# A change to a kernel

A Trainium2 kernel in raw Bass. Each change is traced through the code before it is run; then its result is given, and at the end why.

## The inputs

From the reference program:

~~~python
D_MODEL = 2048
BATCH = 1
SEQ = 256
DEPTH = 1
CHUNK = 64
MIX_WIDTH = D_MODEL
GLA_HEADS = 4
GLA_DV = MIX_WIDTH // 2 // GLA_HEADS
GLA_DK = GLA_DV // 2
GLA_GATE_RANK = 16
GLA_TAU = 16.0
RET_HEADS = 4
RET_DV = MIX_WIDTH // 2 // RET_HEADS
RET_DK = RET_DV
ROPE_BASE = 10000.0
PEER_HEADS = 8
PEER_NKEYS = 128
PEER_N = PEER_NKEYS * PEER_NKEYS
PEER_QDIM = 256
PEER_TOPK = 16
PEER_TOKEN_BLOCK = 128
LN_EPS = 1e-5
DEEPNORM_ALPHA = (2 * DEPTH) ** 0.25
DEEPNORM_BETA = (8 * DEPTH) ** -0.25
PROJ_SIZES = (GLA_HEADS * GLA_DK, GLA_HEADS * GLA_DK, GLA_HEADS * GLA_DV, GLA_HEADS * GLA_DV, GLA_GATE_RANK,
              RET_HEADS * RET_DK, RET_HEADS * RET_DK, RET_HEADS * RET_DV, RET_HEADS * RET_DV)
PROJ_COLS = sum(PROJ_SIZES)
VALUE_SLOTS = (2, 7)
kernel_name = "hybrid_gla_retention_peer_block"
_drawn_inputs = setup_inputs
def setup_inputs(seed: int = 0) -> dict:
    key = jax.random.key(seed)
    ks = jax.random.split(key, 16)
    f32 = jnp.float32
    def nrm(k, shape, scale):
        return jax.random.normal(k, shape, f32) * scale
    col_scale = jnp.concatenate([jnp.full((n,), DEEPNORM_BETA if i in VALUE_SLOTS else 1.0, f32)
                                 for i, n in enumerate(PROJ_SIZES)])
    return {
        "x": nrm(ks[0], (BATCH, SEQ, D_MODEL), 1.0),
        "w_in": nrm(ks[1], (DEPTH, D_MODEL, PROJ_COLS), D_MODEL ** -0.5) * col_scale,
        "w_gla_gate_up": nrm(ks[2], (DEPTH, GLA_GATE_RANK, GLA_HEADS * GLA_DK), GLA_GATE_RANK ** -0.5),
        "b_gla_gate": nrm(ks[3], (DEPTH, GLA_HEADS * GLA_DK), 0.1),
        "gla_norm_g": 1.0 + nrm(ks[4], (DEPTH, GLA_HEADS * GLA_DV), 0.02),
        "ret_norm_g": 1.0 + nrm(ks[5], (DEPTH, RET_HEADS * RET_DV), 0.02),
        "w_out": nrm(ks[6], (DEPTH, MIX_WIDTH, D_MODEL), MIX_WIDTH ** -0.5 * DEEPNORM_BETA),
        "ln1_g": 1.0 + nrm(ks[7], (DEPTH, D_MODEL), 0.02),
        "ln1_b": nrm(ks[8], (DEPTH, D_MODEL), 0.02),
        "w_peer_q": nrm(ks[9], (DEPTH, D_MODEL, PEER_HEADS * PEER_QDIM), D_MODEL ** -0.5),
        "peer_subkeys": nrm(ks[10], (DEPTH, PEER_HEADS, 2, PEER_NKEYS, PEER_QDIM // 2), (PEER_QDIM // 2) ** -0.5),
        "peer_u": nrm(ks[11], (DEPTH, PEER_N, D_MODEL), D_MODEL ** -0.5),
        "peer_v": nrm(ks[12], (DEPTH, PEER_N, D_MODEL), DEEPNORM_BETA),
        "ln2_g": 1.0 + nrm(ks[13], (DEPTH, D_MODEL), 0.02),
        "ln2_b": nrm(ks[14], (DEPTH, D_MODEL), 0.02),
    }
def setup_inputs(seed=0):
    import zlib
    import numpy as np
    out = dict(_drawn_inputs(seed))
    spreads = {}
    factors = {'gla_norm_g': 3.24, 'ret_norm_g': 3.302, 'ln2_g': 2.781, 'ln2_b': 2.788}
    for name, (base, spread) in spreads.items():
        noise = np.random.default_rng([zlib.crc32(name.encode()), seed]).standard_normal(out[name].shape)
        drawn = base * np.exp(spread * noise) if base else spread * noise
        out[name] = jnp.asarray(drawn.astype(out[name].dtype))
    for name, factor in factors.items():
        out[name] = (out[name] * factor).astype(out[name].dtype)
    return out
~~~

## The kernel

This version passes the check below. Parts that the changes do not touch are left out, as marked.

~~~python
import numpy as np
from contextlib import ExitStack
import concourse.bass as bass
from concourse import mybir
F32 = mybir.dt.float32
F32R = mybir.dt.float32r
U32 = mybir.dt.uint32
ALU = mybir.AluOpType
ACT = mybir.ActivationFunctionType
AX = mybir.AxisListType
P = 128
T, D = 256, 2048
TT, KT = T // P, D // P
CH = 64
NCH = T // CH
GH, GDK, GDV = 4, 128, 256
RH, RDK, RDV = 4, 256, 256
RANK = 16
PH, NK, TOPK = 8, 128, 16
COL = 512
EPS = 1e-5
ALPHA = 2 ** 0.25
LOW = -3.0e38
# ... lines 24 to 29 stand in the diff
U_UNROLL = 72
U_TWO = 48
A_END, V_END, B_END, O_END, Q_END = 6, 10, 14, 18, 22
STEPS = 8
VRING = 8
LEAD = 3
RING, HI_RING = 8, 4
LEVELS = 6
LOG_GAMMA = np.log(1.0 - 2.0 ** (-5.0 - np.arange(RH, dtype=np.float32))).astype(np.float32)
KEEP = {"ident": P, "iota": P}
MIX = {"cos": T, "sin": T, "scan": T, "masks": (LEVELS + 1) * P, "decay": 3 * RH * P}
def constants():
    c = {}
    c["ident"] = np.eye(P, dtype=np.float32)
# ... lines 44 to 52 left out
    c["masks"] = np.concatenate([*masks, m == n], axis=1)
# ... lines 54 to 56 left out
    c["decay"] = np.concatenate([b for g in LOG_GAMMA for b in tiles(g)], axis=1)
    p = np.arange(P)
    c["tok"] = np.stack([p, p // 4 * (2 * P) + p % 4], axis=1)
    pack = lambda names: np.ascontiguousarray(np.concatenate([c[k].astype(np.float32) for k in names], axis=1))
    return pack([*KEEP, "tok"]), pack(MIX)
def build(nc, x, w_in, w_up, b_gate, gla_g, ret_g, w_out, ln1_g, ln1_b, w_q, subkeys, peer_u, peer_v,
          ln2_g, ln2_b, keep_c, mix_c, out):
    ctx = ExitStack()
    with ctx:
        sem = lambda name: ctx.enter_context(nc.semaphore(name))
        base = -(-nc.sbuf_base // 64) * 64
        K = 1024
        def at(name, off, shape, dt=F32):
            return nc.alloc_sbuf_tensor_at(name, shape, dt, offset=base + off)
        BIG, HT, WRK, CST = 0, 128 * K, 160 * K, 200 * K
        act_w = at("act_w", BIG, [P, 2, T // 4, P // 2, 4])
        xT = at("xT", HT, [P, 2, KT, T], F32R)
# ... lines 74 to 79 left out
        mixc = at("mixc", WRK, [P, sum(MIX.values())])
        x_sb = at("x_sb", WRK + 13 * K, [P, TT, D])
        o_sb = at("o_sb", WRK + 13 * K, [P, TT, D])
        gains = at("gains", BIG + 96 * K, [P, D])
# ... lines 84 to 86 left out
        wup = at("wup", WRK + 37 * K, [P, GH * GDK])
# ... lines 88 to 91 left out
        q_in = at("q_in", WRK + 29 * K, [P, 4, T])
        a_far = at("a_far", WRK + 33 * K, [P, GH, P])
        q_far = at("q_far", WRK + 35 * K, [P, GH, 4, CH])
# ... lines 95 to 99 left out
        ln1g_sb, ln1b_sb = at("ln1g_sb", BIG + 48 * K, [P, D]), at("ln1b_sb", BIG + 56 * K, [P, D])
        x_again = at("x_again", BIG + 112 * K, [P, TT, D])
        h1_rows = at("h1_rows", BIG + 112 * K, [P, TT, D])
        n_perm = at("n_perm", BIG + 80 * K, [P, TT, D])
# ... lines 104 to 116 left out
        u_raw = [at(f"u_raw{s}", off, [P, 4 * COL]) for s, off in enumerate((WRK, WRK + 8 * K, BIG + 64 * K))]
        u_t = at("u_t", WRK + 16 * K, [P, UR, 4 * P])
        u_lo = at("u_lo", WRK + 16 * K, [P, UR, 4 * P], F32R)
        u_hi = at("u_hi", WRK + 28 * K, [P, UR, 4 * P], F32R)
# ... lines 121 to 125 left out
        pick_tmp = at("pick_tmp", BIG + 112 * K, [P, 4, P])
        pick_at = at("pick_at", BIG + 114 * K, [P, 2, P], U32)
        cross_sb = [at("cross_early", CST + 2560, [P, T]), at("cross_late", CST + 6656, [P, T])]
        HALF = D // 2
        v_raw = at("v_raw", WRK, [P, VRING, HALF])
        v_lo = at("v_lo", WRK, [P, VRING, HALF], F32R)
        v_hi = at("v_hi", HT, [P, 4, HALF], F32R)
        m_hi = at("m_hi", CST + 2560, [P, 2, T], F32R)
        m_lo = at("m_lo", CST, [P, 2, T], F32R)
        v_hi4 = at("v_hi4", BIG + 32 * K, [P, 8, HALF], F32R)
        m_hi4, m_lo4 = at("m_hi4", BIG + 8 * K, [P, 4, T], F32R), at("m_lo4", BIG + 12 * K, [P, 4, T], F32R)
        v_late_raw = at("v_late_raw", HT + 16 * K, [P, 4, HALF])
        v_late_lo = at("v_late_lo", HT + 16 * K, [P, 4, HALF], F32R)
        h1_again = at("h1_again", BIG + 16 * K, [P, TT, D])
# ... lines 140 to 146 stand in the diff
        NEAR = P * (P // 2) * P
        act_dram = nc.dram_tensor("act_dram", [2 * NEAR, 1], F32, kind="Internal").ap()
        act_near = act_dram[0:NEAR].rearrange("(j n) o -> j (n o)", j=P)
        act_far = act_dram[NEAR:2 * NEAR].rearrange("(i j t) o -> i j (t o)", j=P, t=P)
        at_dram = nc.dram_tensor("at_dram", [P, 2 * P], U32, kind="Internal").ap()
        gate_dram = nc.dram_tensor("gate_dram", [P, P], F32, kind="Internal").ap()
        def cols(tensor, table, name):
            off = 0
            for k, n in table.items():
                if k == name:
                    return tensor[:, off:off + n]
                off += n
        ident = cols(keepc, KEEP, "ident")
# ... lines 160 to 168 left out
        shift = small[:, 184:186]
        gmax = small[:, 184:200]
        LOW_ROW = 32
        STACK = LOW_ROW + RANK
        wup_sb = wup[0:STACK, :]
        glrT = at("glrT", CST + 4608, [P, T])
        ps = ctx.enter_context(nc.psum_tensor("ps", [P, 8, 512], F32))
        def bank(i, n=1):
            return ps[:, i:i + n, :].rearrange("p a b -> p (a b)")
        lvl_x = bank(6, 2)
        iota_ps = bank(6)[:, 0:P]
        pick = bank(2, 2).rearrange("p (n a) -> p n a", a=TOPK)
        def tile_w(half, il):
# ... lines 182 to 187 stand in the diff
            return (4 * j + f) % UR
        keep_in, mix_in, glrw_in, wup_in = sem("keep_in"), sem("mix_in"), sem("glrw_in"), sem("wup_in")
        wup_zero, glr_half = sem("wup_zero"), sem("glr_half")
        x_in = [sem(f"x_in{i}") for i in range(4)]
        x_half, raw_half, hi_half, lo_half = sem("x_half"), sem("raw_half"), sem("hi_half"), sem("lo_half")
        raw_in = [sem(f"raw_in{i}") for i in range(RING)]
        step_free, hi_done, lo_done, acc_free = sem("step_free"), sem("hi_done"), sem("lo_done"), sem("acc_free")
        tr_done, tr_hi, tr_lo = sem("tr_done"), sem("tr_hi"), sem("tr_lo")
        glrw_hi, glrw_lo, glr_done, glrT_done, logit_done = (sem(n) for n in ("glrw_hi", "glrw_lo", "glr_done", "glrT_done", "logit_done"))
        logsig_act, b_done, decay_act, decay_d, decay_done = (sem(n) for n in ("logsig_act", "b_done", "decay_act", "decay_d", "decay_done"))
        lvl_diff, lvl_exp, lvl_ready, lvl_mm, lvl_acc = (sem(n) for n in ("lvl_diff", "lvl_exp", "lvl_ready", "lvl_mm", "lvl_acc"))
        far_sb, lvl_free, o_mm, o_norm = sem("far_sb"), sem("lvl_free"), sem("o_mm"), sem("o_norm")
        rot_done, rs_mm, ra_done, ro_mm, ro_norm = (sem(n) for n in ("rot_done", "rs_mm", "ra_done", "ro_mm", "ro_norm"))
        sig_done, stat_done, rstd_done, gains_in = (sem(n) for n in ("sig_done", "stat_done", "rstd_done", "gains_in"))
        x2_in, ln1_in, y_half, h1_out, h1_in, h1_made = (sem(n) for n in ("x2_in", "ln1_in", "y_half", "h1_out", "h1_in", "h1_made"))
        ln1_rows_in = sem("ln1_rows_in")
        n_block = sem("n_block")
        busy_rows = sem("busy_rows")
        sk_in, sk_mm, sk_sb, score_mm, score_sb = (sem(n) for n in ("sk_in", "sk_mm", "sk_sb", "score_mm", "score_sb"))
        soft_d, soft_e, ijg_done, ijg_mm, ijg_sb = (sem(n) for n in ("soft_d", "soft_e", "ijg_done", "ijg_mm", "ijg_sb"))
        u_in = [sem(f"u_in{s}") for s in range(3)]
        ut_done, uhi_done, ulo_done, uparts_free, gelu_done, gelu_free = (
            sem(n) for n in ("ut_done", "uhi_done", "ulo_done", "uparts_free", "gelu_done", "gelu_free"))
        cross_done, u_sum = sem("cross_done"), sem("u_sum")
        iota_done, ones_done, hot_done, spread_mm, spread_free = sem("iota_done"), sem("ones_done"), sem("hot_done"), sem("spread_mm"), sem("spread_free")
        v_in = [sem(f"v_in{i}") for i in range(4)]
        v_hi_done, m_hi_done, v_lo_done, v_free, sum_done = sem("v_hi_done"), sem("m_hi_done"), sem("v_lo_done"), sem("v_free"), sem("sum_done")
        tok_in, picks_done, picks_out, picks_in = sem("tok_in"), sem("picks_done"), sem("picks_out"), sem("picks_in")
        near_out, far_done = sem("near_out"), sem("far_done")
        far_out = [sem(f"far_out{s}") for s in range(2)]
        act_in = [sem(f"act_in{s}") for s in range(2)]
        row_in = [sem(f"row_in{s}") for s in range(S_CHUNK)]
        row_added = sem("row_added")
        last_in, y_done, y_pool, out_done = sem("last_in"), sem("y_done"), sem("y_pool"), sem("out_done")
        v_late, bank_read, gain_ps, shift_ps, shift_done, n_done = (sem(n) for n in ("v_late", "bank_read", "gain_ps", "shift_ps", "shift_done", "n_done"))
        ln_stat, ln_rstd = sem("ln_stat"), sem("ln_rstd")
        win = w_in[0]
        w_rows = lambda w, k: w[2 * k * P:2 * (k + 1) * P, :].rearrange("(k p) n -> p k n", p=P)
        wq_rows = w_q[0].rearrange("(q f l) n -> q l f n", q=4, f=KT)
        u_rows = peer_u[0].rearrange("(i b l) (q d) -> i q l b d", b=4, l=32, q=4)
        v_rows = peer_v[0].rearrange("(i j) d -> i j d", j=P)
        def raw_count(g):
            return 16 * (g + 1) if not isinstance(g, int) or g < O_END else 16 * O_END + 64 * (g + 1 - O_END)
        def used(g, k=STEPS - 1):
            return RING + STEPS * g + k + 1
        def freed(g):
            return g + 1 if g < A_END - 2 else g + 1 - (A_END - 2)
        block = ctx.enter_context(nc.Block())
        @block.sync
        def _(sp):
            def load_step(g, k, w, col):
                sp.wait_ge(step_free, STEPS * g + k + 1)
                sp.dma_start(raw[:, k, :].rearrange("p (k n) -> p k n", k=2), w_rows(w, k)[:, :, bass.ds(col, COL)]).then_inc(raw_in[k], 16)
# ... lines 241 to 266 left out
            for g in range(A_END, B_END):
# ... lines 268 to 276 left out
                if g == A_END + 2:
                    sp.wait_ge(lvl_acc, LEVELS)
                    sp.dma_start(gains[:, 0:D // 2], gla_g[0:1, :].to_broadcast([P, D // 2])).then_inc(gains_in, 16)
                    sp.dma_start(gains[:, D // 2:], ret_g[0:1, :].to_broadcast([P, D // 2])).then_inc(gains_in, 16)
# ... lines 281 to 284 left out
            sp.dma_start(ln1g_sb[:], ln1_g[0:1, :].to_broadcast([P, D])).then_inc(ln1_rows_in, 16)
            sp.dma_start(ln1b_sb[:], ln1_b[0:1, :].to_broadcast([P, D])).then_inc(ln1_rows_in, 16)
# ... lines 287 to 298 left out
            def load_u(i, s):
                for q in range(4):
                    sp.dma_start(u_raw[s][32 * q:32 * q + 32, :].rearrange("p (b d) -> p b d", b=4),
                                 u_rows[bass.ds(i, 1), q].rearrange("i l b d -> l (i b) d")).then_inc(u_in[s], 16)
# ... lines 303 to 314 left out
            def far_store(n, s):
                sp.wait_ge(far_done, n + 1)
                sp.dma_start(act_far[bass.ds(n, 1)].rearrange("i j t -> (i j) t"), far_act[:, s, :]).then_inc(far_out[s], 16)
# ... lines 318 to 321 left out
            with sp.Fori(P // 4 + 2, P // 2) as ii:
                for s in range(2):
                    sp.wait_ge(ut_done, ii * 8 + 4 * s - 4)
                    load_u(ii * 2 + s, s)
                    far_store(ii * 2 + s - 4 - P // 2, s)
            sp.sem_inc(v_free, VRING)
            def load_v(i, s):
                sp.dma_start(v_raw[:, 2 * s:2 * s + 2, :].rearrange("p a b -> p (a b)"), v_rows[bass.ds(i, 1)].rearrange("i j d -> j (i d)")).then_inc(v_in[s], 16)
            for s in range(2):
                sp.wait_ge(ut_done, 4 * (P - 1) + 4 * s)
                load_v(s, s)
                far_store(P // 2 - 4 + s, s)
            sp.wait_ge(uparts_free, UR + 4 * P)
            for s in range(2, 4):
                load_v(s, s)
            for s in range(2):
                far_store(P // 2 - 2 + s, s)
            sp.wait_ge(spread_mm, P - U_SPREAD)
            sp.dma_start(ln2g_sb[:], ln2_g[0:1, :].to_broadcast([P, D])).then_inc(last_in, 16)
            with sp.Fori(1, P // 8 + 1) as ii:
                for s in range(4):
                    sp.wait_ge(v_free, ii * 8 + 2 * s + 2)
                    load_v(ii * 4 + s, s)
            half_row = lambda h: slice(h * HALF, (h + 1) * HALF)
            def beside(n):
                if n < 4:
                    a, c = n // 2, half_row(n % 2)
                    sp.dma_start(h1_again[:, a, c], h1_dram[a * P:(a + 1) * P, c]).then_inc(h1_in, 16)
                elif n < 6:
                    sp.dma_start(ln2b_sb[:, half_row(n - 4)], ln2_b[0:1, half_row(n - 4)].to_broadcast([P, HALF])).then_inc(last_in, 16)
            for ii in range(P // 8 + 1, P // 8 + 3):
                for s in range(4):
                    sp.wait_ge(v_free, ii * 8 + 2 * s + 2)
                    load_v(ii * 4 + s, s)
                    beside((ii - P // 8 - 1) * 4 + s)
            with sp.Fori(P // 8 + 3, P // 4 - 2) as ii:
                for s in range(4):
                    sp.wait_ge(v_free, ii * 8 + 2 * s + 2)
                    load_v(ii * 4 + s, s)
            sp.wait_ge(row_added, P)
            for s in range(4):
                sp.wait_ge(v_free, (P // 4 - 2) * 8 + 2 * s + 2)
                load_v(P - 8 + s, s)
                if s >= 2:
                    sp.dma_start(v_late_raw[:, 2 * s - 4:2 * s - 2, :].rearrange("p a b -> p (a b)"), v_rows[P - 4 + s].rearrange("j d -> j d")).then_inc(v_late, 16)
            for s in range(2):
                sp.wait_ge(v_free, (P // 4 - 1) * 8 + 2 * s + 2)
                load_v(P - 4 + s, s)
            def store(a, b, done, n):
                c = slice(b * COL, (b + 1) * COL)
                sp.wait_ge(done, n)
                sp.dma_start(out[0, a * P:(a + 1) * P, c], h1_again[:, a, c]).then_inc(out_done, 16)
            for b in range(2):
                store(0, b, y_done, b + 1)
            for b in range(2):
                store(0, 2 + b, y_pool, b + 1)
# ... lines 378 to 392 left out
        def _(act):
# ... lines 394 to 511 left out
            def gelu(ii, j, far):
                act.wait_ge(u_sum, ii * 6 + j + 1)
                z = u_bank(j)[:, 0:T]
                if far:
# ... lines 516 to 518 left out
                act.activation(u_bank(j)[:, T:2 * T] if far else tile_w(0, ii * 6 + j), z if far else by_four(z), ACT.Gelu).then_inc(gelu_done, 1)
            def u_tile(ii, j, late=0, far=False):
# ... lines 521 to 523 left out
                gelu(ii, j - 2, far)
            def ones(n):
                act.activation(act_w[:, 1, 4 * n:4 * n + 4].rearrange("p q (a i) t -> p (q a) (i t)", i=P // 4), iota.unsqueeze(1).to_broadcast([P, 8, P]),
# ... lines 527 to 544 left out
            for i in range(U_TURN // 6 * 6, U_SPREAD + 2):
                u_tile(i // 6, i % 6, 1)
                if i == U_TURN + 1:
# ... lines 548 to 550 left out
                    act.dma_start(at_dram, pick_at[:].rearrange("p s k -> p (s k)")).then_inc(picks_out, 16)
# ... lines 552 to 557 left out
            for j in range(6):
                u_tile(U_SPREAD // 6 + 1, j, 1, far=True)
# ... lines 560 to 564 left out
            with act.Fori(U_SPREAD // 6 + 2, P // 6) as ii:
                for j in range(6):
                    u_tile(ii, j, 1, far=True)
            u_tile(P // 6, 0, 1, far=True)
            u_tile(P // 6, 1, 1, far=True)
            cross(P // 6, 0, 1)
            gelu(P // 6, 0, True)
            def v_first(s):
# ... lines 573 to 575 left out
                act.wait_ge(spread_free, P - U_SPREAD)
# ... lines 577 to 598 left out
                v_first(s)
            for s in range(2, 4):
                v_high(0, s, 0)
            with act.Fori(1, P // 8) as ii:
                for s in range(4):
                    v_high(ii, s, 0)
            act.wait_ge(gelu_free, P - U_SPREAD)
            with act.Fori(P // 8, P // 4 - 1) as ii:
                for s in range(4):
                    v_high(ii, s, 1)
            for s in range(4):
                v_high(P // 4 - 1, s, 1, last=True)
            def last_scaled(a, b, n):
                act.wait_ge(shift_done, n)
                act.activation(h1_again[:, a, b * COL:(b + 1) * COL], h1_again[:, a, b * COL:(b + 1) * COL], ACT.Identity,
                               bias=shift[:, a:a + 1], scale=rstd[:, a:a + 1]).then_inc(n_done, 1)
            act.wait_ge(last_in, 48)
            for b in range(4):
                act.wait_ge(bank_read, b + 1)
                act.activation(bank(b), ln2g_sb[:, b * COL:(b + 1) * COL], ACT.Copy).then_inc(gain_ps, 1)
            for b in (2, 3):
                last_scaled(0, b, 1)
            for b in range(3):
                act.wait_ge(bank_read, 5 + b)
                act.activation(bank(4 + b), ln2b_sb[:, b * COL:(b + 1) * COL], ACT.Copy).then_inc(shift_ps, 1)
            last_scaled(1, 3, 2)
        def stat_block(dve, y, c):
            for a in range(TT):
                dve.bn_stats(stat6[:, 4 * a + c, :], y[:, a, c * COL:(c + 1) * COL])
        def norm_apply(dve, o, gain, shift, a, done):
            dve.scalar_tensor_tensor(o, o, mv[:, a, 0:1], gain, ALU.subtract, ALU.mult)
            dve.drain()
            dve.scalar_tensor_tensor(o, o, rstd[:, a:a + 1], shift, ALU.mult, ALU.add).then_inc(done, 1)
        def part(row, f0, n):
            return row.rearrange("p (q f l) -> p q f l", q=4, f=KT)[:, :, f0:f0 + n, :]
# ... lines 634 to 639 left out
        def _(dve):
# ... lines 641 to 655 left out
            dve.tensor_tensor(glrT[0:STACK, :], bank(4)[0:STACK, 0:T], glr_x[0:STACK, :], ALU.add).then_inc(glrT_done, 1)
# ... lines 657 to 659 left out
            for h in range(GH):
                dve.tensor_scalar(k_out[:, h, :], bank(5, 2)[:, h * T:(h + 1) * T], bias4[:, h:h + 1], 0.0, ALU.add, ALU.min)
# ... lines 662 to 665 left out
            for h in range(GH):
                dve.tensor_tensor_scan(b_cum[:, h, :], mc("scan"), k_out[:, h, :], 0.0, ALU.mult, ALU.add)
# ... lines 668 to 671 left out
            dve.tensor_tensor(chunks(lvl_q), chunks(b_cum)[:, :, CH - 1:CH].to_broadcast([P, GH * NCH, CH]), chunks(b_cum), ALU.subtract).then_inc(decay_d, 1)
            gq, gk = proj_n[:, 0:4, :], proj_n[:, 4:8, :]
            dve.wait_ge(acc_free, 2 + 2)
            dve.tensor_scalar(gq, gq, float(np.float32(GDK ** -0.5)), None, ALU.mult)
# ... lines 676 to 683 left out
            dve.tensor_tensor(q_far[:, :, 1, :], q_in[:, :, 3 * CH:4 * CH], whole(2).to_broadcast([P, GH, CH]), ALU.mult)
            dve.drain()
            dve.tensor_tensor(q_far[:, :, 2:4, :].rearrange("p h c n -> p h (c n)"), q_far[:, :, 0:2, :].rearrange("p h c n -> p h (c n)"),
                              whole(1).to_broadcast([P, GH, 2 * CH]), ALU.mult).then_inc(decay_done, 1)
            dve.drain()
            masks = mc("masks").rearrange("p (l n) -> p l n", l=LEVELS + 1)
            def gather(n):
# ... lines 691 to 693 left out
                if n == 0:
                    dve.tensor_tensor(a8, s, masks[:, LEVELS:LEVELS + 1, :].to_broadcast([P, 8, P]), ALU.mult).then_inc(lvl_free, 1)
# ... lines 696 to 698 left out
                else:
                    dve.drain()
                    dve.copy_predicated(a8, masks[:, n - 1:n, :].bitcast(U32).to_broadcast([P, 8, P]), s).then_inc(lvl_acc, 1)
            cos2, sin2 = (mc(n).unsqueeze(1).to_broadcast([P, 2, T]) for n in ("cos", "sin"))
            def rotate(g):
# ... lines 704 to 714 left out
                dve.tensor_tensor(dst[:, :, 1, :], t2, rot_tmp[:, :, 1, :], ALU.add).then_inc(rot_done, 1)
            x4 = lvl_x.rearrange("p (h t) -> p h t", h=GH)
            for l in range(LEVELS):
# ... lines 718 to 722 left out
                dve.tensor_tensor(blocks(lvl_e), bb, bb[:, :, m - 1:m].to_broadcast([P, GH * T // (2 * m), 2 * m]), ALU.subtract).then_inc(lvl_diff, 1)
# ... lines 724 to 745 left out
            for h in range(GH):
# ... lines 747 to 749 left out
                dve.tensor_tensor(o_sb[:, :, c], both_heads(h), gains[:, c].unsqueeze(1).to_broadcast([P, TT, GDV]), ALU.mult).then_inc(o_norm, 1)
# ... lines 751 to 754 left out
            dve.scalar_tensor_tensor(v4, v4, EPS, mva[:, :, 0:4, 1], ALU.add, ALU.add).then_inc(stat_done, 1)
# ... lines 756 to 760 left out
            def ret_norm():
# ... lines 762 to 765 left out
                dve.tensor_scalar(pairs(var16)[:, :, 4:8], mva[:, :, 4:8, 1], EPS, None, ALU.add).then_inc(stat_done, 1)
# ... lines 767 to 794 left out
            for g in range(B_END, O_END - 1):
                c = slice((g - B_END) * COL, (g - B_END + 1) * COL)
                dve.wait_ge(step_free, used(g))
                dve.scalar_tensor_tensor(y_sb[:, :, c], x_again[:, :, c], float(ALPHA),
                                         ps[:, 2 * (g % 2):2 * (g % 2) + 2, :], ALU.mult, ALU.add).then_inc(acc_free, 1)
                dve.drain()
                stat_block(dve, y_sb, g - B_END)
            def y_last(a):
                g, c = O_END - 1, slice(3 * COL, 4 * COL)
                ins = dve.scalar_tensor_tensor(y_sb[:, a, c], x_again[:, a, c], float(ALPHA), ps[:, 2 * (g % 2) + a, :], ALU.mult, ALU.add)
# ... lines 805 to 811 left out
                dve.tensor_scalar(var16[:, a:a + 1], mv[:, a:a + 1, 1], EPS, None, ALU.add).then_inc(ln_stat, 1)
            in_perm = lambda row, f0, n: row.rearrange("p (f q l) -> p q f l", f=KT, q=4)[:, :, f0:f0 + n, :]
# ... lines 814 to 838 left out
            for a in range(TT):
                dve.tensor_tensor(h1_rows[:, a, :], h1_rows[:, a, :], ln1b_sb[:], ALU.add).then_inc(h1_made, 1)
# ... lines 841 to 853 left out
            def route_best(stage, part):
# ... lines 855 to 868 left out
                elif stage == 3:
# ... lines 870 to 873 left out
                    for n in sums:
                        h = n % PH
                        dve.tensor_tensor(cand[:, n, :].rearrange("p (a b) -> p a b", a=TOPK),
                                          v[:, h, 0, :].unsqueeze(2).to_broadcast([P, TOPK, TOPK]),
                                          v[:, h, 1, :].unsqueeze(1).to_broadcast([P, TOPK, TOPK]), ALU.add)
# ... lines 879 to 891 left out
            def route_split():
# ... lines 893 to 898 left out
                dve.tensor_tensor(tops[:], tops[:], gmax[:].unsqueeze(2).to_broadcast([P, TT * PH, TOPK]), ALU.subtract).then_inc(soft_d, 1)
                dve.tensor_copy(sel_f[:], sel_ab[:])
            def route_pick(s, a, stage, part):
# ... lines 902 to 904 left out
                if stage == 0:
                    dve.wait_ge(iota_done, 1)
                    dve.tensor_tensor(pick, iota_ps[:, 0:TOPK].unsqueeze(1).to_broadcast([P, 4 * TOPK, TOPK]),
                                      sel_f[:, s, a * PH + h0:a * PH + h0 + 4].rearrange("p n k -> p (n k)").unsqueeze(2).to_broadcast([P, 4 * TOPK, TOPK]),
                                      ALU.is_equal)
                elif stage == 1:
                    dve.tensor_tensor(p4, p4, idx_f[:, a, h0:h0 + 4, s, :].unsqueeze(2).to_broadcast([P, 4, TOPK, TOPK]), ALU.mult)
                else:
                    dve.tensor_reduce(ijg[:, s, a, h0 * TOPK:(h0 + 4) * TOPK], pick, AX.X, ALU.add).then_inc(ijg_done, 1)
            def route_gates():
                dve.wait_ge(soft_e, 1)
                dve.drain()
                dve.tensor_reduce(gmax[:], tops[:], AX.X, ALU.add)
# ... lines 918 to 920 left out
                dve.tensor_tensor(ijg[:, 2].rearrange("p a (h k) -> p (a h) k", k=TOPK), tops[:],
                                  rstd[:].unsqueeze(2).to_broadcast([P, TT * PH, TOPK]), ALU.mult).then_inc(ijg_done, 1)
# ... lines 923 to 927 left out
            def u_add(ii, j, late=0):
                dve.wait_ge(cross_done, ii * 6 + j + 1)
                z = u_bank(j)[:, 0:T]
                dve.tensor_tensor(z, z, cross_sb[late][:], ALU.add).then_inc(u_sum, 1)
            for i in range(U_TURN // 6 * 6):
                for f in range(4):
                    u_quarter(i // 6, i % 6, f, three=6 <= i < U_TWO)
                    if i > 1 and f == 2:
                        u_add(i // 6, i % 6 - 2)
                    if i < 24 and i % 3 < 2 and f % 2:
                        n = i // 3 * 2 + i % 3
                        route_best(n % 8, 4 * (f // 2) + 2 + n // 8)
                    elif U_PICK <= i and f == 1:
                        n = i - U_PICK
                        route_pick(n // 12, n // 6 % 2, n % 3, n // 3 % 2)
                if i == 24:
                    route_split()
                elif i == 30:
                    route_gates()
# ... lines 947 to 963 stand in the diff
                dve.tensor_tensor(far, far, later, ALU.mult)
                dve.drain()
                dve.tensor_tensor(pick_at[:, 0, :], far, near, ALU.add).then_inc(picks_done, 1)
            place_picks()
            with dve.Fori(U_TURN // 6, U_SPREAD // 6) as ii:
                for j in range(6):
                    for f in range(4):
                        u_quarter(ii, j, f)
                        if f == 2:
                            u_add(ii, j - 2, 1)
            for i in range(U_SPREAD // 6 * 6, U_SPREAD):
                for f in range(4):
                    u_quarter(i // 6, i % 6, f)
                    if f == 2:
                        u_add(i // 6, i % 6 - 2, 1)
            def hot_rows(q):
                if not isinstance(q, int) or q:
                    dve.wait_ge(spread_mm, q)
                dve.tensor_tensor(hot_j[:], iota.unsqueeze(1).to_broadcast([P, 4, P]),
                                  bank(4)[:, bass.ds(T + q * 4, 4)].unsqueeze(2).to_broadcast([P, 4, P]), ALU.is_equal)
            def hot_cols(q):
                for k in range(4):
                    t = bass.ds(q * 4 + k, 1)
                    ins = dve.tensor_scalar(hot_i[:, k, :], iota_ps, pick_i[:, t], bank(5)[:, t], ALU.is_equal, ALU.mult)
                ins.then_inc(hot_done, 1)
            def spread(q, r):
                dve.drain()
                dve.wait_ge(spread_mm, q + 1)
                g4 = act_w[:, :, bass.ds(q, 1)].rearrange("p h q i t -> p h (q i) t")
# ... lines 993 to 999 left out
            def u_spread_tile(ii, j, spreads=True, weighs=True):
                q = ii * 6 + j - U_SPREAD
# ... lines 1002 to 1013 left out
            for i in range(U_SPREAD, U_UNROLL):
                if i == U_SPREAD + 2:
                    dve.wait_ge(ones_done, 16)
                    dve.wait_ge(gelu_done, U_SPREAD)
                u_spread_tile(i // 6, i % 6, spreads=i > U_SPREAD + 1, weighs=i > U_SPREAD + 2)
            with dve.Fori(U_UNROLL // 6, 16) as ii:
                for j in range(6):
                    u_spread_tile(ii, j)
            dve.wait_ge(near_out, 64)
            with dve.Fori(16, P // 6) as ii:
                for j in range(6):
                    u_spread_tile(ii, j)
            for j in range(2):
                u_spread_tile(P // 6, j)
            weigh(P // 6, -1)
            spread(P - U_SPREAD - 2, 0)
            u_add(P // 6, 0, 1)
            spread(P - U_SPREAD - 1, 1)
            weigh(P // 6, 0)
# ... lines 1033 to 1039 stand in the diff
                dve.tensor_tensor(sp_w[:, k], sp_w[:, k], sp_gate[:, k], ALU.mult)
            def v_low(ii, s, half, last=False, added=()):
                vh = [v_hi4[:, 2 * s + h, :] if last else v_hi[:, 2 * (s % 2) + h, :] for h in range(2)]
                mh, ml = (m_hi4[:, s, :], m_lo4[:, s, :]) if last else (m_hi[:, s % 2, :], m_lo[:, s % 2, :])
                late = last and s >= 2
                raw_v, lo_v = ((v_late_raw if late else v_raw), (v_late_lo if late else v_lo))
                n = 2 * s - 4 if late else 2 * s
                dve.wait_ge(v_hi_done, ii * 8 + 2 * s + 1)
                dve.tensor_tensor(lo_v[:, n, :], raw_v[:, n, :], vh[0].bitcast(F32), ALU.subtract)
                for chunk, c in added:
                    row_add(chunk, c)
                dve.wait_ge(m_hi_done, ii * 4 + s + 1)
                dve.tensor_tensor(by_four(ml), tile_w(half, ii * 4 + s - P // 2 * half), by_four(mh.bitcast(F32)), ALU.subtract).then_inc(v_lo_done, 1)
                dve.wait_ge(v_hi_done, ii * 8 + 2 * s + 2)
                dve.tensor_tensor(lo_v[:, n + 1, :], raw_v[:, n + 1, :], vh[1].bitcast(F32), ALU.subtract).then_inc(v_lo_done, 1)
            v_low(0, 0, 0)
            u_add(P // 6, 1, 1)
# ... lines 1057 to 1063 stand in the diff
            def v_low_added(ii, h, half, size=S_CHUNK):
                n = ii - S_FIRST
                weights(n, h, size)
                for s in range(4):
                    v_low(ii, s, half, added=[(n, c) for c in range(size) if c * 4 // S_CHUNK == s])
            with dve.Fori(S_FIRST // 2, P // 16) as i2:
                for h in range(2):
                    v_low_added(i2 * 2 + h, h, 0)
            with dve.Fori(P // 16, (S_FIRST + S_END) // 2 - 1) as i2:
                for h in range(2):
                    v_low_added(i2 * 2 + h, h, 1)
            v_low_added(S_FIRST + S_END - 2, 0, 1)
            v_low_added(S_FIRST + S_END - 1, 1, 1, P - (S_END - 1) * S_CHUNK)
            for ii in range(S_FIRST + S_END, P // 4 - 1):
                for s in range(4):
                    v_low(ii, s, 1)
            for s in range(4):
                v_low(P // 4 - 1, s, 1, last=True)
            dve.wait_ge(h1_in, 64)
            dve.wait_ge(last_in, 48)
            def last_bank(a, b):
                c = slice(b * COL, (b + 1) * COL)
                if 4 * a + b < 7:
                    dve.wait_ge(sum_done, 4 * a + b + 1)
                ins = dve.scalar_tensor_tensor(h1_again[:, a, c], h1_again[:, a, c], float(ALPHA), bank(4 * a + b), ALU.mult, ALU.add)
                if 4 * a + b < 7:
                    ins.then_inc(bank_read, 1)
                dve.drain()
                dve.bn_stats(stat6[:, 4 * a + b, :], h1_again[:, a, c])
            def last_moments(a):
                dve.drain()
                dve.bn_aggr(mv[:, a, :], stat6[:, 4 * a:4 * a + 4, :])
                dve.drain()
                dve.tensor_scalar(var16[:, a:a + 1], mv[:, a:a + 1, 1], EPS, None, ALU.add).then_inc(ln_stat, 1)
            def last_shift(a):
                dve.wait_ge(ln_rstd, 3 + a)
                dve.scalar_tensor_tensor(shift[:, a:a + 1], mv[:, a, 0:1], -1.0, rstd[:, a:a + 1], ALU.mult, ALU.mult).then_inc(shift_done, 1)
            def last_apply(a, b):
                c = slice(b * COL, (b + 1) * COL)
                dve.wait_ge(gain_ps, b + 1)
                if a:
                    dve.wait_ge(shift_ps, b + 1)
                norm_apply(dve, h1_again[:, a, c], bank(b), bank(4 + b) if a else ln2b_sb[:, c], a, y_done)
            dve.memset(power[:], -0.5)
# ... lines 1108 to 1122 left out
        def _(pool):
# ... lines 1124 to 1149 left out
            lo_steps(O_END, range(2))
            for a in range(TT):
                ln_power(1 + a, slice(a, a + 1))
            pool.wait_ge(n_block, 10)
            lo_steps(O_END, range(2, STEPS))
            with pool.Fori(O_END + 1, Q_END) as g:
                lo_steps(g, range(STEPS))
            def u_low(ii, n):
                r = n % UR
                pool.wait_ge(uhi_done, ii * 24 + n + 1)
                pool.tensor_tensor(u_lo[:, r, :], u_t[:, r, :], u_hi[:, r, :].bitcast(F32), ALU.subtract).then_inc(ulo_done, 1)
            with pool.Fori(0, P // 6) as ii:
                for n in range(24):
# ... lines 1163 to 1169 stand in the diff
                for k in range(n * S_CHUNK, min(P, (n + 1) * S_CHUNK)):
                    pool.indirect_dma_start(sp_w[:, k:k + 1], None, act_dram, bass.IndirectOffsetOnAxis(ap=sp_at[:, 0, k:k + 1], axis=0)).then_inc(act_in[n % 2], 16)
            def row_gather(n):
                for k in range(n * S_CHUNK, min(P, (n + 1) * S_CHUNK)):
# ... lines 1174 to 1180 stand in the diff
                pool.wait_ge(far_out[s], 16 * P // 4)
            pool.dma_start(sp_at[:].rearrange("p s k -> p (s k)"), at_dram).then_inc(picks_in, 16)
            pool.dma_start(sp_gate[:], gate_dram).then_inc(picks_in, 16)
            pool.wait_ge(near_out, 64)
            pool.wait_ge(picks_in, 32)
            pool.wait_ge(uparts_free, UR + 4 * P)
            act_gather(0)
            act_gather(1)
            for n in range(S_END):
                row_gather(n)
                if n + 2 < S_END:
                    act_gather(n + 2)
            def last_rest(a, b, n):
                o, c = h1_again[:, a, b * COL:(b + 1) * COL], slice(b * COL, (b + 1) * COL)
                pool.wait_ge(n_done, n)
                pool.tensor_tensor(o, o, ln2g_sb[:, c], ALU.mult)
                pool.drain()
                pool.tensor_tensor(o, o, ln2b_sb[:, c], ALU.add).then_inc(y_pool, 1)
# ... lines 1199 to 1204 left out
        def _(pe):
# ... lines 1206 to 1331 left out
            def head_out(h, near, far, ret):
                v = [proj_v[:, a, K * ret + h * GDV:K * ret + (h + 1) * GDV] for a in range(TT)]
                o = [bank(4 + h)[:, a * GDV:(a + 1) * GDV] for a in range(TT)]
                pe.matmul(o[0], near(h, 0), v[0], start=True, stop=True)
                pe.matmul(o[1], near(h, 1), v[1], start=True, stop=False)
                return pe.matmul(o[1], far(h), v[0], start=False, stop=True)
# ... lines 1338 to 1418 left out
            def spread(q, r, first):
# ... lines 1420 to 1424 left out
                ins.then_inc(spread_mm, 1)
            def u_tile(ii, j, begun=True, spreads=False, first=False, weighed=True):
                i = ii * 6 + j
                if spreads and weighed:
                    pe.wait_ge(gelu_free, i - U_SPREAD - 2)
# ... lines 1430 to 1432 left out
                for f in range(4):
                    if spreads and f == 1:
                        spread(i - U_SPREAD, j % 2, first)
# ... lines 1436 to 1461 left out
            for i in range(U_TURN, U_SPREAD):
                u_tile(i // 6, i % 6)
            for i in range(U_SPREAD, U_UNROLL):
                u_tile(i // 6, i % 6, spreads=True, first=i < U_SPREAD + 2, weighed=i > U_SPREAD + 2)
            with pe.Fori(U_UNROLL // 6, P // 6) as ii:
                for j in range(6):
                    u_tile(ii, j, spreads=True)
            for j in range(2):
                u_tile(P // 6, j, spreads=True)
            def v_products(s, h, a, start=False, last=False, stop=False, cs=range(2)):
                t = slice(a * P, (a + 1) * P)
                mh, ml = (m_hi4[:, s, t], m_lo4[:, s, t]) if last else (m_hi[:, s % 2, t], m_lo[:, s % 2, t])
                vh = v_hi4[:, 2 * s + h, :] if last else v_hi[:, 2 * (s % 2) + h, :]
# ... lines 1475 to 1481 stand in the diff
                for a in (1, 0):
                    if a == 0:
                        pe.wait_ge(gelu_free, P - U_SPREAD)
                    for h in range(2):
                        if a:
                            pe.wait_ge(v_lo_done, h + 1)
                        ins = v_products(0, h, a, start=True)
                        if a == 0:
                            ins.then_inc(v_free, 1)
            def v_tile(i, s):
                for h in range(2):
                    pe.wait_ge(v_lo_done, 2 * i + h + 1)
                    for a in range(TT):
                        ins = v_products(s, h, a)
                    ins.then_inc(v_free, 1)
            pe.wait_ge(spread_free, P - U_SPREAD)
# ... lines 1498 to 1510 left out
_INS = ["x", "w_in", "w_gla_gate_up", "b_gla_gate", "gla_norm_g", "ret_norm_g", "w_out", "ln1_g", "ln1_b",
        "w_peer_q", "peer_subkeys", "peer_u", "peer_v", "ln2_g", "ln2_b"]
def kernel(**inputs):
# ... lines 1514 to 1522 left out
    args.append(nc.dram_tensor("out_0", (1, T, D), F32, kind="ExternalOutput").ap())
# ... lines 1524 to 1526 left out
~~~

## The check

Each version is built for the chip and then run in the instruction-level simulator with its race detector on. The run must end, and the outputs must be finite and agree with the reference within bounds. A version can fail by a data race, a semaphore race, a deadlock, NaN or inf, wrong values, a read of memory that it has not written, or a refusal by the build. The simulator fills memory that was never written with NaN and refuses most reads of bytes that still belong to an earlier tile. The race detector takes semaphore waits and drains, with what follows from them, as order. Queue order serves between TensorE's matmuls and transposes, except in the row-tile case below; on another engine it does not order a compute instruction's write after an earlier compute instruction's read, whatever the distance. It also counts as data races, when nothing orders them, two engines on one PSUM bank and 32-partition quadrant, reads included; two matmuls from different row tiles of one tiling mode into one bank and quadrant; and two Pool instructions in which different Q7 cores both read or both write the same 16 partitions, the cores being counted from each operand's start partition. A wait on an engine's compute instruction covers its earlier compute instructions. Most reads of SBUF or PSUM bytes last written under another tensor's name are refused, padding included.

## Change 1, to the kernel above

~~~diff
--- before.py
+++ after.py
@@ -24,6 +24,7 @@
 GQ, GV, GLR = 0, 1024, 3072
 RQ, RV = GLR + RANK, GLR + RANK + 2048
 U_PICK, U_TURN, U_SPREAD = 25, 51, 64
+FAR = 768
 S_CHUNK, S_FIRST = 5, 2
 S_END = -(-P // S_CHUNK)
 UR = 6
@@ -140,7 +141,7 @@
         sp_at = at("sp_at", CST + 4608, [P, 2, P], U32)
         sp_gate = at("sp_gate", CST + 5632, [P, P])
         sp_w = at("sp_w", CST + 6144, [P, P])
-        sp_rows = at("sp_rows", HT + 16 * K, [P, S_CHUNK, COL])
+        sp_rows = at("sp_rows", HT + 16 * K, [P, S_CHUNK, FAR])
         ln2g_sb = at("ln2g_sb", WRK + 32 * K, [P, D])
         ln2b_sb = at("ln2b_sb", BIG, [P, D])
         h1_dram = nc.dram_tensor("h1_dram", [T, D], F32, kind="Internal").ap()
@@ -182,6 +183,7 @@
             return act_w[:, half, :, bass.ds(il, 1), :].rearrange("p q o t -> p q (o t)")
         def by_four(row):
             return row.rearrange("p (q t) -> p q t", t=4)
+        far_sum = bank(6, 2)[:, 2 * COL - FAR:2 * COL]
         def u_bank(i):
             return bank((0, 1, 7)[i % 3])
         def slot(j, f):
@@ -947,17 +949,16 @@
             route_pick(1, 1, 2, 1)
             def place_picks():
                 i, j = ijg[:, 0, 1, :], ijg[:, 1, 1, :]
-                near, far, later, row = (pick_tmp[:, n, :] for n in range(4))
+                near, far, later = (pick_tmp[:, n, :] for n in range(3))
                 dve.wait_ge(tok_in, 16)
                 dve.drain()
                 dve.tensor_scalar(near, j, float(P * P // 2), tok[:, 1:2], ALU.mult, ALU.add)
                 dve.tensor_scalar(far, i, float(P * P), tok[:, 0:1], ALU.mult, ALU.add)
                 dve.tensor_scalar(later, i, float(P // 2), None, ALU.is_ge)
-                dve.tensor_scalar(row, j, float(D // COL), float(D // COL - 1), ALU.mult, ALU.add)
                 dve.drain()
                 dve.scalar_tensor_tensor(near, i, 4.0, near, ALU.mult, ALU.add)
                 dve.scalar_tensor_tensor(far, j, float(P), far, ALU.mult, ALU.add)
-                dve.scalar_tensor_tensor(pick_at[:, 1, :], i, float(P * D // COL), row, ALU.mult, ALU.add)
+                dve.scalar_tensor_tensor(pick_at[:, 1, :], i, float(P), j, ALU.mult, ALU.add)
                 dve.drain()
                 dve.tensor_tensor(far, far, near, ALU.subtract)
                 dve.drain()
@@ -1033,7 +1034,7 @@
             def row_add(n, c):
                 dve.drain()
                 dve.wait_ge(row_in[c], n * 16 + 16)
-                dve.scalar_tensor_tensor(bank(7), sp_rows[:, c, :], sp_w[:, bass.ds(n * S_CHUNK + c, 1)], bank(7), ALU.mult, ALU.add).then_inc(row_added, 1)
+                dve.scalar_tensor_tensor(far_sum, sp_rows[:, c, :], sp_w[:, bass.ds(n * S_CHUNK + c, 1)], far_sum, ALU.mult, ALU.add).then_inc(row_added, 1)
             def weights(n, h, size):
                 k = slice(n * S_CHUNK, n * S_CHUNK + size) if isinstance(n, int) else bass.ds(n * S_CHUNK, size)
                 dve.wait_ge(act_in[h], (n - h) * (8 * S_CHUNK) + 16 * S_CHUNK if size == S_CHUNK else (n - h) * (8 * S_CHUNK) + 16 * size)
@@ -1057,7 +1058,7 @@
             weigh(P // 6, 1)
             for s in range(1, 4):
                 v_low(0, s, 0)
-            dve.memset(bank(7), 0.0)
+            dve.memset(far_sum, 0.0)
             dve.wait_ge(picks_in, 32)
             for s in range(4):
                 v_low(1, s, 0)
@@ -1163,7 +1164,6 @@
                     u_low(ii, n)
             for n in range(8):
                 u_low(P // 6, n)
-            v_parts = peer_v[0].rearrange("e (c d) -> (e c) d", d=COL)
             def act_gather(n):
                 if n > 1:
                     pool.wait_ge(act_in[n % 2], 16 * S_CHUNK * (n // 2))
@@ -1174,7 +1174,7 @@
                     c = k % S_CHUNK
                     if n:
                         pool.wait_ge(row_added, k - S_CHUNK + 1)
-                    pool.indirect_dma_start(sp_rows[:, c, :], None, v_parts, bass.IndirectOffsetOnAxis(ap=sp_at[:, 1, k:k + 1], axis=0)).then_inc(row_in[c], 16)
+                    pool.indirect_dma_start(sp_rows[:, c, :], None, peer_v[0], bass.IndirectOffsetOnAxis(ap=sp_at[:, 1, k:k + 1], axis=0), element_offset=D - FAR).then_inc(row_in[c], 16)
             pool.wait_ge(spread_mm, P - U_SPREAD)
             pool.wait_ge(hot_done, P - U_SPREAD)
             for s in range(2):
@@ -1475,7 +1475,8 @@
                 vl = v_late_lo[:, 2 * s - 4 + h, :] if last and s >= 2 else v_lo[:, 2 * s + h, :]
                 for p, (m, v) in enumerate(((mh, vh), (mh, vl), (ml, vh))):
                     for c in cs if (a, h) != (1, 1) else (0,):
-                        ins = pe.matmul(bank(4 * a + 2 * h + c), m, v[:, c * 512:(c + 1) * 512], start=start and p == 0, stop=stop and p == 2)
+                        n = COL if (a, h) != (1, 1) else HALF - FAR
+                        ins = pe.matmul(bank(4 * a + 2 * h + c)[:, 0:n], m, v[:, c * COL:c * COL + n], start=start and p == 0, stop=stop and p == 2)
                 return ins
             def v_begin():
                 pe.wait_ge(gelu_free, P - U_SPREAD - 2)
~~~

### Trace

1. The diff, hunk by hunk.
- `FAR = 768`: new constant.
- `sp_rows` goes from [P, 5, 512] to [P, 5, 768] at `HT + 16 * K`.
- `far_sum = bank(6, 2)[:, 256:1024]`: columns 256..511 of bank 6 and all of bank 7.
- `place_picks`: `row` removed; `pick_at[:, 1, :]` becomes `i * P + j`.
- `row_add` and the `memset`: `bank(7)` becomes `far_sum`.
- `v_parts` removed; `row_gather` reads `peer_v[0]` with `element_offset=D - FAR`.
- `v_products`: for `(a, h) == (1, 1)` the matmul writes `bank(6)[:, 0:256]` instead of 512 columns.

2. Does `sp_rows` fit? 5 × 768 × 4 = 15360 bytes, from HT + 16384 to HT + 31744. HT spans 128K to 160K, which is 32768 bytes, so the tile ends 1024 bytes below WRK. `v_hi` is 4 × 1024 × 4 = 16384 bytes from HT and ends where `sp_rows` begins. `v_late_raw` covers HT + 16K to HT + 32K, and its load follows `sp.wait_ge(row_added, P)`, so the wider rows are read before they are overwritten. The newly covered bytes, HT + 26624 to HT + 31744, lie in `xT`'s region (2 × 16 × 256 × 4 = 32768 bytes). The first gather follows `pool.wait_ge(uparts_free, UR + 4 * P)`; what else may be named there in the left-out lines among 74 to 116 is not seen.

3. Is the row index right? Before: `i * (P * D // COL) + j * 4 + 3` = (128 i + j) × 4 + 3, the last 512-column part of expert 128 i + j. After: 128 i + j indexes rows of `peer_v[0]`, [16384, 2048], offset 1280. For i = j = 0 the gather reads elements 1280..2047 of row 0. For i = j = 127 it reads row 16383 up to its last element, in bounds. The removed `tensor_scalar` carried no wait or increment, and both `dve.drain()` lines remain. How the builder treats a 768-wide destination against a 2048-wide source row is not printed, and the Trainium skill does not say.

4. Do the columns tile the output? `bank(4 * a + 2 * h + c)` with a = 1, h = 1, c = 0 is bank 6, output columns 1024..1535 of tokens 128..255. n = `HALF - FAR` = 256, so TensorE fills columns 1024..1279. `far_sum` starts at bank 6 column 256, which is output column 1280, and runs 768 columns to 2047. `last_bank(1, 2)` and `last_bank(1, 3)` read banks 6 and 7 whole. Every column has exactly one producer, so the arithmetic is consistent. The matmul output of 256 fp32 lies in one bank.

5. Are the VectorE operands legal? `row_add` takes `sp_rows` from SBUF, a pointer scalar from SBUF, and one PSUM tensor input, `far_sum`, with an fp32 write. The Trainium skill, page "PSUM — Partial Sum Buffer", allows one PSUM tensor input and 4-byte writes. A two-bank operand of 768 contiguous columns has the form of `bank(5, 2)` slices. `start=True` in `v_begin` clears written-bits over bank 6, not data, and no matmul addresses columns 256..511, so the VectorE sums there keep their values.

6. Who now touches bank 6 during the v phase? Before the change TensorE wrote banks 0..6 and VectorE alone wrote bank 7. Now VectorE's `memset(far_sum, 0.0)` and 128 `row_add` calls read and write bank 6 on all 128 partitions, while `v_products(s, 1, 1)` writes bank 6 on all four quadrants for each tile i = 0..127. The same page states that two engines on one bank and quadrant collide even at disjoint columns. The check counts this as a data race. The question is whether semaphores order each pair.

7. The `memset` against tile 0's write to bank 6. In `v_begin`, a = 1, h = 1 waits `v_lo_done >= 2` and writes bank 6, with no increment since `a` is 1. Then a = 0 increments `v_free`. VectorE runs `v_low(0, 1..3, 0)` and then the `memset`. Its last wait is `v_hi_done >= 8`. Those waits lead to ScalarE's `v_high`, whose body is left out (lines 577 to 598). `v_hi` has two slots (`s % 2`), so `v_high(0, 2)` has to wait for tile 0 to be consumed. Tile 0 can therefore be ordered before the `memset`. By the same reuse `v_high(0, 3)` can order tile 1.

8. The `memset` against tiles 2 and 3. `v_low(0, 2, 0)` raises `v_lo_done` to 5 and 6, and `v_low(0, 3, 0)` to 7 and 8. `v_tile(3, 3)` waits `v_lo_done >= 2 * 3 + 1 + 1 = 8` for h = 1, then writes bank 2 or 3 for a = 0 and bank 6 for a = 1. The increment to 8 comes from the instruction before the `memset`, so the wait does not cover the `memset`. In the other direction, tile 3's h = 1 matmuls need the value 8, which the last instruction of `v_low(0, 3, 0)` produces. Between that instruction and `dve.memset(far_sum, 0.0)` no wait is printed; `dve.wait_ge(picks_in, 32)` comes after. No chain can order the matmul before the `memset`, nor the reverse. The pair is unordered on bank 6, quadrants 0..3.

9. The `row_add` calls, first trip. `S_FIRST // 2 = 1`, so i2 = 1, h = 0 gives ii = 2, n = 0. `c * 4 // 5` maps c = 0, 1 to s = 0, and c = 2, 3, 4 to s = 1, 2, 3. In `v_low(2, 0)` (tile 8) VectorE waits `v_hi_done >= 17`, then `row_add(0, 0)` with `dve.drain()` and `row_in[0] >= 16`. Tile 7's h = 1 matmuls were released by `v_lo_done = 16`. With two `v_hi` slots, `v_hi_done = 17` needs only the slot of tile 6, h = 0. `row_in[0]` comes from the Pool gather, which for n = 0 waits on nothing of tile 7. No printed line orders `row_add(0, 0)` with tile 7's write of bank 6.

10. Middle and last trips. ii = 16, n = 14, s = 1: `row_add(14, 2)` in tile 65 stands in the same relation to tile 64, released at `v_lo_done = 130`. `S_END` = 26; the last call has ii = 27, n = 25, size 128 − 125 = 3, so c = 0, 1, 2 in tiles 108 and 109, against tiles 107 and 108. `row_in[c]` there follows `row_added`, VectorE's own count, which says nothing of TensorE's current tile.

11. Semaphore counts. `row_added` still totals 25 × 5 + 3 = 128 = P. Each `row_in[c]` gets 16 per gather, one gather per row as before. The last matmul of `v_products` is still returned as `ins`, so `v_free` keeps its count. No wait value changes.

12. The `memset` against earlier users of bank 6. `iota_ps` is `bank(6)[:, 0:P]`, read by `hot_cols` on VectorE before the v phase. It occupies columns 0..127, outside `far_sum`, so its contents are untouched by the wider clear.

13. Weighing. Space, indices, column coverage and counts close. The builder's handling of `element_offset` with a 768-wide destination is unseen and is the one thing that could act earlier. The printed lines give one fault that holds on every schedule for the detector: VectorE and TensorE on bank 6 with no order, first at `dve.memset(far_sum, 0.0)` against the h = 1, a = 1 matmuls of tiles 2 and 3, then at `row_add`. The forecast is a data race by PSUM bank conflict.

Verdict before the run: it fails with a data race (chance of passing: 4 in 100).

### Result

The version failed with a data race.

~~~text
PsumBankConflict: PSUM bank conflict (core 0): DVE WRITE(ps) and the earlier PE WRITE(ps) both use PSUM bank 6, partitions 0-31, and nothing orders them: the earlier instruction is PE instruction #7789 and engine DVE is only synchronized with PE instructions through #7768.
Prior Instruction I-13751 :  PE Matmult out=[dt.float32@ps_set+3072:[[4096, 128], [1, 256]]] in=[dt.float32r@v_hi_114_set+1024:[[4096, 128], [1, 256]], dt.float32r@m_lo_116_set+128:[[512, 128], [1, 128]]] start_tensor_calc=False stop_tensor_calc=False tile_size=(128, 128) tile_position=(0, 0)  update:S[v_free]++1
Current Instruction I-6015 : DVE Memset out=[dt.float32@ps_set+3328:[[4096, 128], [1, 768]]] mode=Const constant=0 
~~~

## Trying a fix

Steps 7 and 8 found this pair. Current I-6015 is the memset of `far_sum`, +3328 being bank 6 column 256; prior I-13751, PE #7789, writes bank 6 columns 0..255, and VectorE knows PE only through #7768. The repair must keep VectorE out of bank 6 until TensorE has finished, including `row_add`.

~~~diff
--- before.py
+++ after.py
@@ -184,5 +184,5 @@
         def by_four(row):
             return row.rearrange("p (q t) -> p q t", t=4)
-        far_sum = bank(6, 2)[:, 2 * COL - FAR:2 * COL]
+        far_low = cross_sb[1][:, 0:FAR - COL]
         def u_bank(i):
             return bank((0, 1, 7)[i % 3])
@@ -1035,5 +1035,7 @@
                 dve.drain()
                 dve.wait_ge(row_in[c], n * 16 + 16)
-                dve.scalar_tensor_tensor(far_sum, sp_rows[:, c, :], sp_w[:, bass.ds(n * S_CHUNK + c, 1)], far_sum, ALU.mult, ALU.add).then_inc(row_added, 1)
+                w = sp_w[:, bass.ds(n * S_CHUNK + c, 1)]
+                dve.scalar_tensor_tensor(far_low, sp_rows[:, c, 0:FAR - COL], w, far_low, ALU.mult, ALU.add)
+                dve.scalar_tensor_tensor(bank(7), sp_rows[:, c, FAR - COL:FAR], w, bank(7), ALU.mult, ALU.add).then_inc(row_added, 1)
             def weights(n, h, size):
                 k = slice(n * S_CHUNK, n * S_CHUNK + size) if isinstance(n, int) else bass.ds(n * S_CHUNK, size)
@@ -1059,5 +1061,7 @@
             for s in range(1, 4):
                 v_low(0, s, 0)
-            dve.memset(far_sum, 0.0)
+            dve.drain()
+            dve.memset(far_low, 0.0)
+            dve.memset(bank(7), 0.0)
             dve.wait_ge(picks_in, 32)
             for s in range(4):
@@ -1087,4 +1091,7 @@
                 if 4 * a + b < 7:
                     dve.wait_ge(sum_done, 4 * a + b + 1)
+                if 4 * a + b == 6:
+                    dve.tensor_copy(bank(6)[:, 2 * COL - FAR:COL], far_low)
+                    dve.drain()
                 ins = dve.scalar_tensor_tensor(h1_again[:, a, c], h1_again[:, a, c], float(ALPHA), bank(4 * a + b), ALU.mult, ALU.add)
                 if 4 * a + b < 7:
~~~

During the products VectorE touches only bank 7 and `cross_late`, whose 256 columns hold the extra sums and whose last printed reader is `u_add(P // 6, 1, 1)`. The copy into bank 6 follows `sum_done` 7, likely TensorE's last increment there, and precedes `bank_read` 7. Counts stay the same. Risks: a left-out tensor sharing CST + 6656 to CST + 7680, and the gather's row pitch with `element_offset`, which the first fault may have hidden. Passing is still likelier. Chance of passing: 78 in 100.

The patched version read memory that it had not written, or went out of bounds.

~~~text
RuntimeError: Attempt to read data for sbuf tensor cross_late_111 (id: 68) accessed memory that's potentially conflicting with
  - small_64 (line 71, 
~~~

### A second try, on top of the first

The first fault is gone: the run no longer reports bank 6. The first patch fell short in how long it kept `cross_late` alive, a risk its forecast named. The new message, cut after "line 71, ", refuses a read of `cross_late` whose bytes may belong to `small`. That tensor holds `shift` and likely `stat6`, `mv`, `var16`, `rstd` and `power`. After the memset of `far_low` VectorE next writes such names at `dve.memset(power[:], -0.5)` and in the first `last_bank` call, yet the copy reads `far_low` only in `last_bank(1, 2)`, likely the refused read. The sums must leave `cross_late` before the first of those writes. `h1_again` is loaded by then, so sums divided by `ALPHA` can be added to its columns 1280 to 1535, and the later product with `ALPHA` restores them. Bank 6's upper half then only has to be zero, once TensorE has finished.

~~~diff
--- before.py
+++ after.py
@@ -1087,4 +1087,7 @@
             dve.wait_ge(h1_in, 64)
             dve.wait_ge(last_in, 48)
+            dve.drain()
+            dve.scalar_tensor_tensor(h1_again[:, 1, D - FAR:D - COL], far_low, float(1 / ALPHA), h1_again[:, 1, D - FAR:D - COL], ALU.mult, ALU.add)
+            dve.drain()
             def last_bank(a, b):
                 c = slice(b * COL, (b + 1) * COL)
@@ -1092,5 +1095,5 @@
                     dve.wait_ge(sum_done, 4 * a + b + 1)
                 if 4 * a + b == 6:
-                    dve.tensor_copy(bank(6)[:, 2 * COL - FAR:COL], far_low)
+                    dve.memset(bank(6)[:, 2 * COL - FAR:COL], 0.0)
                     dve.drain()
                 ins = dve.scalar_tensor_tensor(h1_again[:, a, c], h1_again[:, a, c], float(ALPHA), bank(4 * a + b), ALU.mult, ALU.add)
~~~

The last read of `far_low` now comes before every printed write to the final normalization's statistics, and `h1_in` 64 covers the rows it adds to. The scale cancels up to fp32 rounding, and the zeroed half of bank 6 keeps `last_bank(1, 2)` at its full width. No count or space changes. What remains is a left-out write to `small` during the products, or a wrong row pitch in the gather; both look less likely than a pass. Chance of passing: 77 in 100.

The patched version passed the check.

The run confirms that the patched version passes, the gather's values included; it was not run on a chip. The patch cures the fault: while TensorE's products run, VectorE no longer touches bank 6. Given up are far sums held wholly in PSUM and one instruction per `row_add`. Both tries guessed at left-out placements. The first forecast's "touches only bank 7 and `cross_late`" holds for the far sums alone, since `v_low` writes other SBUF tiles. Its "must keep VectorE out of bank 6" is stricter than the rule: semaphore waits that order each pair of accesses would also have met it.

## Why change 1 failed

The rule, in the check and in the Trainium skill, page "PSUM — Partial Sum Buffer": two engines on one bank and quadrant need a semaphore order, even at disjoint columns.

The original kernel cleared and summed in `bank(7)`, which `else (0,)` kept free of these matmuls.

The first patch brought a second fault, under the rule that most reads of bytes last written under another tensor's name are refused. Its sums had to leave `cross_late` before `small` was written again.

On a chip (not run) the page settles harm where the accesses overlap: `PSUM_COLLISION`, status 1004, VectorE writes mostly dropped.

The trace in hindsight. Steps 6 and 8 decided it: VectorE joins TensorE on bank 6, and the `memset` is unordered against tiles 2 and 3. Step 8 worked the argument for tile 3. The message likely names tile 2: its matmul has an even s with h = 1 and a = 1 and increments `v_free`, which `v_begin` does only for a == 0.

One slip in step 8: "writes bank 2 or 3 for a = 0"; `cs=range(2)` writes both banks 2 and 3. Step 5 cites the wrong precedent for a two-bank operand: each printed slice `bank(5, 2)[:, h * T:(h + 1) * T]` is 256 columns wide and lies in one bank, whereas `pick = bank(2, 2)` does span two.

Steps 7 and 9 rested on the left-out `v_high`. A tile has 12 + 9 = 21 matmuls, and the message's two PE numbers are 21 apart, which supports step 7's order through tile 1. Step 3's doubt on `element_offset` is settled: the build accepted it, and the patched version passed with right values. The `row_add` conflict of steps 9 and 10 was not reported, the `memset` failing first; the patched version lacks it, its sums lying in bank 7 and in SBUF.

To carry over. When a VectorE accumulator in PSUM is widened or moved, convert its column range to banks and check each bank against every read and write by another engine in the same phase. Two engines on disjoint columns of one bank and quadrant still need a semaphore order. If a part moves into another tensor's SBUF bytes, check that nothing writes them under another name before its last read.
